# A change to a kernel

A Trainium2 kernel in Tile. Each change is traced through the code before it is run; then its result is given, and at the end why.

## The inputs

From the reference program:

~~~python
D_MODEL = 1024
BATCH = 1
SEQ = 1024
DEPTH = 1
DEC_BATCH = 8
DEC_SEQ = 4
PAST_LEN = 2048
PAGE_SIZE = 128
D_CONV = 512
CONV_WIDTH = 31
HEAD_DIM = 64
HEADS_PER_GROUP = 4
GROUPS = ((128, 1), (512, 4), (2048, 16))
N_ATT_HEADS = HEADS_PER_GROUP * len(GROUPS)
D_ATT = N_ATT_HEADS * HEAD_DIM
D_ATT_OUT = HEADS_PER_GROUP * HEAD_DIM
D_FF = ((8 * D_MODEL + 3 * 256 - 1) // (3 * 256)) * 256
D_PLE = 256
BLK = 128
N_IN = 2 * D_CONV + 3 * D_ATT + 2 * D_MODEL
EPS = 1e-6
NEG_INF = -1e30
kernel_name = "hybrid_conformer_dilated_attn_decode_step"
_first_inputs = setup_inputs
_narrow_inputs = setup_inputs
~~~

The reference program's inputs, by name, type and shape:

~~~text
x_prompt: float32 [1, 1024, 1024]
x_sample: float32 [8, 4, 1024]
state_conv: float32 [1, 8, 30, 512]
cache_kv_g0: float32 [1, 8, 128, 2, 4, 64]
cache_kv_g1: float32 [1, 8, 512, 2, 4, 64]
cache_kv_g2: float32 [1, 8, 2048, 2, 4, 64]
p_prompt: float32 [1, 1, 1024, 256]
p_sample: float32 [1, 8, 4, 256]
g_mix: float32 [1, 1024]
w_in: float32 [1, 1024, 5376]
w_dw: float32 [1, 31, 512]
b_dw: float32 [1, 512]
ln_g: float32 [1, 512]
ln_b: float32 [1, 512]
w_conv_out: float32 [1, 512, 1024]
w_att_out: float32 [1, 256, 1024]
w_out: float32 [1, 1024, 1024]
g_ffn: float32 [1, 1024]
w_ffn_gate: float32 [1, 1024, 2816]
w_ffn_up: float32 [1, 1024, 2816]
w_ffn_down: float32 [1, 2816, 1024]
g_ple: float32 [1, 1024]
w_ple_gate: float32 [1, 1024, 1024]
w_ple: float32 [1, 256, 1024]
g_final: float32 [1024]
~~~

## The kernel

This version passes the check below. Parts that the changes do not touch are left out, as marked.

~~~python
import math
from collections import deque
from contextlib import ExitStack
import concourse.bass as bass
import concourse.tile as tile
from concourse import mybir
from concourse._compat import with_exitstack
F32 = mybir.dt.float32
F32R = mybir.dt.float32r
I32 = mybir.dt.int32
AF = mybir.ActivationFunctionType
OP = mybir.AluOpType
AX = mybir.AxisListType.X
PSUM = bass.MemoryType.PSUM
DRAM = bass.MemoryType.DRAM
D = 1024
DC = 512
TP = 1024
T = 1056
NCH = 3
C = 352
CP = (352, 352, 320)
KD = 8
FT = 22
F_CHUNKS = (6, 6, 5, 5)
EPS = 1e-6
NEG = -1e30
DIL = (1, 4, 16)
NB = (8, 8, 8)
SOFF = (0, 132, 261, 390)
V_MIX, V_FFN, V_PLE, V_FIN, V_BDW, V_LNG, V_LNB, V_WDW = 0, 8, 16, 24, 32, 36, 40, 44
V_N = V_WDW + 4 * 31
PRIO = 300
Q = 264
NS = 2
KEPT = (2, 3, 4, 5, 6)
@with_exitstack
def hybrid_layer(ctx: ExitStack, tc: tile.TileContext, I, O):
    nc = tc.nc
    te, ve, ac, gp, sy = nc.tensor, nc.vector, nc.scalar, nc.gpsimd, nc.sync
    def pool(name, **kw):
        return tc.tile_pool(name=name, bufs=1, reuse_waits="tile", **kw)
    consts = ctx.enter_context(pool("consts"))
    dram = ctx.enter_context(tc.tile_pool(name="dram", bufs=1, space=DRAM))
    wp = ctx.enter_context(pool("w"))
    hs_ = ExitStack()
    hp = hs_.enter_context(pool("h"))
    psx = ctx.enter_context(tc.tile_pool(name="psx", bufs=2, space=PSUM, reuse_waits="tile"))
    ident = consts.tile([128, 128], F32, name="ident")
    ones = consts.tile([128, 128], F32, name="ones")
    vec = consts.tile([128, V_N], F32, name="vec")
    ve.memset(ones, 1.0)
    def vcol(i):
        return vec[:, i:i + 1]
# ... lines 55 to 59 left out
    for i in range(FT):
        order += [(I["w_fg"][i], 8, "pair"), (I["w_fu"][i], 8, "pair")]
    for fc, nf in enumerate(F_CHUNKS):
        order += [(I["w_fd"][fc, i, :, :nf], nf) for i in range(8)]
    order += [(I["w_pg"][i], 8) + ("kept",) * (i in KEPT) for i in range(8)]
    order += [(I["w_pg"][i], 8) for i in range(7) if i not in KEPT]
    order = deque(order)
    staged, ready = deque(), deque()
    keep = [None]
    last_act = [None]
    def stage():
        if order:
            src, n, *kind = order.popleft()
            st = wp.tile([128, 8, 128], F32, name="wst", tag="wst", bufs=2)
            sy.dma_start(st[:, :n, :], src)
            staged.append((st, n, *kind))
    def prepare():
        if staged and "pair" not in staged[0]:
            st, n, *kind = staged.popleft()
            p, b = (keep[0], len(KEPT)) if kind else (wp, 2)
            hi = p.tile([128, 8, 128], F32R, name="whi", tag="whi", bufs=b)
            lo = p.tile([128, 8, 128], F32R, name="wlo", tag="wlo", bufs=b)
            with tc.high_priority(offset=PRIO):
                last_act[0] = ac.activation(hi[:, :n, :], st[:, :n, :], AF.Copy)
                ve.tensor_tensor(lo[:, :n, :], st[:, :n, :], hi[:, :n, :].bitcast(F32), op=OP.subtract)
            ready.append((hi, lo))
            stage()
    def slab():
        if not ready:
            prepare()
        w = ready.popleft()
        prepare()
        return w
    def mm3(ps, w, ks, rhs):
        hi, lo = w
        n = len(ks)
        for i, (k, (rh, rl)) in enumerate(zip(ks, rhs)):
            te.matmul(ps, hi[:, k, :], rh, start=(i == 0), stop=False)
            te.matmul(ps, hi[:, k, :], rl, start=False, stop=False)
            te.matmul(ps, lo[:, k, :], rh, start=False, stop=(i == n - 1))
    STEPS = ("M1", "M5", "M6", "M3", "M7", "M2", "M4")
    def pair_parts(px, n_pairs):
        tags = ((wp, "whi"), (wp, "wlo"), (px, "wx"))
        count = [0]
        def part(x, k):
            p, tag = tags[count[0] % 3]
            count[0] += 1
            t = p.tile([128, 2, k, 128], F32R, name="wq", tag=tag, bufs=2)
            last_act[0] = ac.activation(t[:, 0], x, AF.Copy)
            ve.tensor_tensor(t[:, 1], x, t[:, 0].bitcast(F32), op=OP.subtract)
            return t
        def total(a, b, op, k):
            t = px.tile([128, k, 128], F32, name="ws", tag="ws", bufs=3)
            ve.tensor_tensor(t, a, b, op=op)
            return t
# ... lines 115 to 120 left out
            def s1_():
                sums[1] = total(a21, a22, OP.add, k)
                return part(sums[1], k)
            yield s1_
            def s2_():
                sums[2] = total(sums[1], a11, OP.subtract, k)
                return part(sums[2], k)
# ... lines 128 to 131 left out
            def last():
                t = part(a22, k)
                stage()
                stage()
                return t
            yield last
    class Parts:
        def __init__(self, px, n_pairs, ahead=5):
            self.it, self.ahead, self.made = pair_parts(px, n_pairs), ahead, deque()
        def make(self):
            with tc.high_priority(offset=PRIO):
                f = next(self.it, None)
                if f:
                    self.made.append(f())
        def next(self):
            while len(self.made) <= self.ahead:
                n = len(self.made)
                self.make()
                if len(self.made) == n:
                    break
            return self.made.popleft()
    def mm_part(ps, w, h, start, k):
        for i in range(k):
            te.matmul(ps, w[:, 0, i], h[:, 0, i], start=start and i == 0, stop=False, skip_group_check=True)
            te.matmul(ps, w[:, 0, i], h[:, 1, i], start=False, stop=False, skip_group_check=True)
            te.matmul(ps, w[:, 1, i], h[:, 0, i], start=False, stop=i == k - 1, skip_group_check=True)
    def split(hi, lo, x):
        ac.activation(hi, x, AF.Copy)
        ve.tensor_tensor(lo, x, hi.bitcast(F32), op=OP.subtract)
    def split_gain(hi, lo, x, g):
        ac.activation(hi, x, AF.Copy, scale=g)
        ve.scalar_tensor_tensor(lo, x, g, hi.bitcast(F32), op0=OP.mult, op1=OP.subtract)
    copies = deque()
    def pace(n=1):
        for _ in range(n):
            if copies and last_act[0] is not None:
                dst, src = copies.popleft()
                with tc.issue_after(last_act[0].ins):
                    ac.dma_start(dst, src)
    for nm, rows in (("kg1", 128), ("vg1", 128), ("kg2", 128), ("vg2", 128)):
        for q in range(4):
            copies.append((O["o_" + nm][32 * q:32 * q + 32], I[nm][32 * q:32 * q + 32, 1:, :]))
    for nm in ("kg0", "vg0"):
        copies.append((O["o_" + nm], I[nm][0:32, 4:, :]))
    for b in range(8):
        for q in range(4):
            copies.append((O["o_rest2"][b, 32 * q:32 * q + 32], I["rest2"][b, 32 * q:32 * q + 32]))
    bg, bga = deque(), deque()
    def pump(n, q=None):
        q = bg if q is None else q
        for _ in range(n):
            if q:
                q.popleft()()
    def misc():
        return psx.tile([128, 512], F32, name="misc", tag="misc")
    J3 = (0, 128, 224)
    def rstd_cols(p, sqs, n=float(D)):
        w = 3 * len(sqs)
        ps = misc()
        for i, sq in enumerate(sqs):
            sq = sq if isinstance(sq, list) else [sq]
            for j, o in enumerate(J3):
                for n_, s_ in enumerate(sq):
                    te.matmul(ps[:, 3 * i + j:3 * i + j + 1], s_[:, o:o + 128], ones[:, 0:1],
                              start=n_ == 0, stop=n_ == len(sq) - 1)
        t = p.tile([128, 3, 9], F32, name="nv", tag="nv", bufs=2)
# ... lines 198 to 200 left out
        ve.tensor_scalar(yi, v.bitcast(I32), 1, None, op0=OP.logical_shift_right)
# ... lines 202 to 207 left out
    def rstd_rows(cols, i=0):
        ps = misc()
        for j, o in enumerate(J3):
            te.transpose(ps[:, o:o + 128], cols[:, 3 * i + j:3 * i + j + 1].to_broadcast([128, 128]), ident)
        return ps[:, :C]
    def rstd(p, sq):
        return rstd_rows(rstd_cols(p, [sq]))
    def new_h():
        hi = hp.tile([128, KD, C], F32R, name="hhi", tag="hhi", bufs=3)
        lo = hp.tile([128, KD, C], F32R, name="hlo", tag="hlo", bufs=3)
        return hi, lo
    hT = [None] * NCH
    def pairs(t, n=KD):
        hi, lo = t
        return [(hi[:, k, :], lo[:, k, :]) for k in range(n)]
    ple_d = dram.tile([128, KD, T], F32, name="pled")
    gc_d = [dram.tile([128, T], F32, name=f"gcd{m}") for m in range(KD)]
    ga_d = [dram.tile([128, 2, T], F32, name=f"gad{m}") for m in range(KD)]
    x_d = [dram.tile([128, T], F32, name=f"xd{m}") for m in range(KD)]
    mid_d = [dram.tile([128, T], F32, name=f"midd{f}") for f in range(FT)]
    c_d = [dram.tile([128, 4, C], F32, name=f"cd{c}") for c in range(NCH)]
    scr = [dram.tile([3, 32, 256], F32, name=f"scr{g}") for g in range(3)]
    evs = ExitStack()
    ev = evs.enter_context(pool("ev"))
    def et_tile():
        return ev.tile([128, T], F32, name="et", tag="et", bufs=2)
    p1 = ExitStack()
    mm1 = p1.enter_context(tc.tile_pool(name="mm1", bufs=6, space=PSUM, reuse_waits="tile"))
    def mmtile(p):
        return p.tile([128, 512], F32, name="mm", tag="mm")
    p0 = ExitStack()
    xp = p0.enter_context(pool("x"))
    pin = xp.tile([128, NCH, 2, C], F32, name="pin")
    phl = xp.tile([128, 2, NCH, 2, C], F32R, name="phl")
# ... lines 242 to 244 left out
    for c in range(NCH):
        x = xp.tile([128, KD, C], F32, name="x", tag="x", bufs=3)
        xt.append(x)
    def load_x(c):
        for q in range(4):
            sy.dma_start(xt[c][:, 2 * q:2 * q + 2], I["x"][c, :, 2 * q:2 * q + 2])
    load_x(0)
    sy.dma_start(vec, I["vec"])
    sy.dma_start(ident, I["ident"])
    for c in range(1, NCH):
        sy.dma_start(pin[:, c], I["p"][c])
    stage()
    load_x(1)
    load_x(2)
    split(phl[:, 0, 0], phl[:, 1, 0], pin[:, 0])
    wple = slab()
    def squares(c):
        x = xt[c]
        sqs = []
        for q in range(4):
            sq = xp.tile([128, 2, C], F32, name="sq", tag="sq", bufs=8)
            ac.activation(sq, x[:, 2 * q:2 * q + 2], AF.Square)
            sqs.append(sq)
        if c == 0:
            for q in range(1, 4):
                ve.tensor_tensor(sqs[0], sqs[0], sqs[q], op=OP.add)
        else:
            gp.tensor_tensor(sqs[0], sqs[0], sqs[1], op=OP.add)
            ve.tensor_tensor(sqs[2], sqs[2], sqs[3], op=OP.add)
            ve.tensor_tensor(sqs[0], sqs[0], sqs[2], op=OP.add)
# ... lines 275 to 277 left out
    def scale(c, r):
        x = xt[c]
        hT[c] = hi, lo = new_h()
        for k in range(KD):
            ve.scalar_tensor_tensor(x[:, k], x[:, k], vcol(V_MIX + k), r, op0=OP.mult, op1=OP.mult)
            ac.activation(hi[:, k], x[:, k], AF.Copy)
            (gp if k % 2 else ve).tensor_tensor(lo[:, k], x[:, k], hi[:, k].bitcast(F32), op=OP.subtract)
    def ple_tiles(m0, w):
        ets = [xp.tile([128, T], F32, name="pe", tag="pe", bufs=5) for _ in range(4)]
        for c in range(NCH):
            for m in range(4):
                ps = mmtile(mm1)
                mm3(ps[:, :C], w, [2 * m, 2 * m + 1],
                    [(phl[:, 0, c, k], phl[:, 1, c, k]) for k in range(2)])
                ac.activation(ets[m][:, c * C:(c + 1) * C], ps[:, :C], AF.Copy)
        for m in range(4):
            sy.dma_start(ple_d[:, m0 + m], ets[m])
    with tc.high_priority(offset=PRIO):
        cols = [rstd_cols(xp, [squares(0)]), rstd_cols(xp, [squares(c) for c in (1, 2)])]
        scale(0, rstd_rows(cols[0]))
# ... lines 298 to 301 left out
    with tc.high_priority(offset=PRIO):
# ... lines 303 to 306 left out
    def proj(evac, psp):
        w = slab()
        for c in range(NCH):
            ps = mmtile(psp)
            mm3(ps[:, :C], w, range(KD), pairs(hT[c]))
            with tc.high_priority(offset=PRIO):
                evac(c, ps)
        if psp is mm1:
            pace(1)
    cv = ExitStack()
    up = cv.enter_context(pool("u"))
    acc = up.tile([128, 4, T], F32, name="acc")
    U = up.tile([128, 4, 30 + TP], F32, name="U")
    Us = up.tile([128, 4, 8, 34], F32, name="Us")
    win = up.tile([128, 32, 31], F32, name="win")
    ve.memset(U[:, :, 0:30], 0.0)
    sy.dma_start(Us, I["state"])
    def conv_ops(ct):
        w0 = V_WDW + 31 * ct
        def first():
            ve.tensor_scalar(acc[:, ct, :TP], U[:, ct, :TP], vcol(w0), vcol(V_BDW + ct),
                             op0=OP.mult, op1=OP.add)
        bg.append(first)
        def tap(j):
            def f():
                ve.scalar_tensor_tensor(acc[:, ct, :TP], U[:, ct, j:j + TP], vcol(w0 + j),
                                        acc[:, ct, :TP], op0=OP.mult, op1=OP.add)
            return f
        for j in range(1, 31):
            bg.append(tap(j))
        def samp():
            u = Us[:, ct]
            src = bass.AP(tensor=u.tensor, offset=u.offset, ap=[u.ap[0], [34, 8], [1, 4], [1, 31]])
            wv = vec[:, w0:w0 + 31]
            wb = wv[:, None, :].to_broadcast([128, 32, 31]).rearrange("p (b n) j -> p b n j", n=4)
            w4 = win.rearrange("p (b n) j -> p b n j", n=4)
            ve.tensor_tensor(w4, src, wb, op=OP.mult)
        def samp2():
            so = acc[:, ct, TP:].rearrange("p (n b) -> p b n", b=8)
            w4 = win.rearrange("p (b n) j -> p b n j", n=4)
            ve.tensor_reduce(so, w4, axis=AX, op=OP.add)
            ve.tensor_scalar(acc[:, ct, TP:], acc[:, ct, TP:], vcol(V_BDW + ct), None, op0=OP.add)
        bg.append(samp)
        bg.append(samp2)
    def layer_norm():
        s2s = []
        for c in range(NCH):
            a = acc[:, :, c * C:(c + 1) * C]
            t = up.tile([128, 2, C], F32, name="lt", tag="lt", bufs=2)
            ve.tensor_tensor(t, a[:, :2], a[:, 2:], op=OP.add)
            ve.tensor_tensor(t[:, 0], t[:, 0], t[:, 1], op=OP.add)
            ps = misc()
            te.matmul(ps[:, :C], ones, t[:, 0], start=True, stop=True)
            s2 = up.tile([128, C], F32, name="ls", tag="ls", bufs=3)
            for k in range(4):
# ... lines 362 to 364 left out
                else:
                    q = up.tile([128, C], F32, name="lq", tag="lq", bufs=2)
                    ac.activation(q, a[:, k], AF.Square)
                    ve.tensor_tensor(s2, s2, q, op=OP.add)
            s2s.append(s2)
        cols = rstd_cols(up, s2s, float(DC))
        for c in range(NCH):
# ... lines 372 to 377 left out
    for ct in range(4):
        sig = et_tile()
        proj(lambda c, ps: ac.activation(sig[:, c * C:(c + 1) * C], ps[:, :C], AF.Sigmoid), mm1)
        def glu(c, ps):
            n = CP[c]
            ve.tensor_tensor(U[:, ct, 30 + c * C:30 + c * C + n], ps[:, :n], sig[:, c * C:c * C + n],
                             op=OP.mult)
            if n < C:
                ve.tensor_tensor(Us[:, ct, :, 30:34].rearrange("p b n -> p n b"),
                                 ps[:, n:C].rearrange("p (n b) -> p n b", b=8),
                                 sig[:, TP:].rearrange("p (n b) -> p n b", b=8), op=OP.mult)
        proj(glu, mm1)
        conv_ops(ct)
    sy.dma_start(O["o_convp"], U[:, :, TP:TP + 30])
    sy.dma_start(O["o_convs"], Us)
    for dst in gc_d + [d[:, 0] for d in ga_d]:
        et = et_tile()
        proj(lambda c, ps: ac.activation(et[:, c * C:(c + 1) * C], ps[:, :C], AF.Sigmoid), mm1)
        sy.dma_start(dst, et)
    pump(1000)
    with tc.high_priority():
        layer_norm()
# ... lines 400 to 403 left out
    ohi = op_.tile([128, 2, T], F32R, name="ohi")
    olo = op_.tile([128, 2, T], F32R, name="olo")
    sp = os_.enter_context(pool("samp", side="right"))
    p2 = ExitStack()
    ap_ = p2.enter_context(pool("att"))
    psm = p2.enter_context(tc.tile_pool(name="mm2", bufs=2, space=PSUM, reuse_waits="tile"))
    pss = p2.enter_context(tc.tile_pool(name="ps_s", bufs=2, space=PSUM, reuse_waits="tile"))
    psn = p2.enter_context(tc.tile_pool(name="ps_n", bufs=1, space=PSUM, reuse_waits="tile"))
    ap_.tile([128, 3, 8, 2], F32, name="mcol", tag="mcol", bufs=2)
    for nm, sh, b in ([(f"vt{g}", [128, 8, 2, 65], 1) for g in range(3)] +
                      [("pt", [128, 512], 2), ("bcot", [128, 2, 512], 2), ("negm", [128, 3, 8, 2], 1),
                       ("rl", [128, 8], 2), ("S2", [128, 2, 1024], 1), ("S1", [128, 2, 1536], 1),
                       ("mrow", [2, TP], 1), ("bias", [128, 2, 256], 1)] +
                      [(nm, [128, T], 1) for nm in "qkv"] + [("S0", [128, 2, 1920], 1)]):
        ap_.tile(sh, F32, name=nm, tag=nm, bufs=b)
    CK = 8
    oacc = sp.tile([128, 3, 64], F32, name="oacc")
    sv = sp.tile([128, 8, 3], F32, name="sv")
    def sample_ops(g):
        n_new = 4 if g == 0 else 1
        nk = 128 + n_new
        st = {}
        def load():
            st["s"] = sp.tile([128, 132], F32, name="sc", tag="sc", bufs=1)
            st["b"] = sp.tile([128, 132], F32, name="sbias", tag="sbias", bufs=1)
            sy.dma_start(st["b"][:, :nk], I["sbias"][:, SOFF[g]:SOFF[g + 1]])
            st["q"] = a = sp.tile([128, 64], F32, name="sq", tag="sq", bufs=2)
            sy.dma_start(a, scr[g][0].rearrange("t (h d) -> (t h) d", d=64))
            for i, nm in ((1, "k"), (2, "v")):
                st[nm] = b = sp.tile([128, 4, 64], F32, name="sn" + nm, tag="sn" + nm, bufs=1)
                if g == 0:
                    for j in range(4):
                        sy.dma_start(b[32 * j:32 * j + 32],
                                     scr[g][i].rearrange("(n b) (h d) -> (b h) n d", n=4, d=64))
                else:
                    sy.dma_start(b[:, 0], scr[g][i].rearrange("t (h d) -> (t h) d", d=64))
        def k_part(kt, off, n):
            gp.tensor_tensor(kt, kt, st["q"][:, None, :].to_broadcast([128, n, 64]), op=OP.mult)
            ve.tensor_reduce(st["s"][:, off:off + n], kt, axis=AX, op=OP.add)
        def smax():
            s = st["s"][:, :nk]
            ve.tensor_tensor(s, s, st["b"][:, :nk], op=OP.add)
            ve.tensor_reduce(sv[:, 0, g:g + 1], s, axis=AX, op=OP.max)
            ve.tensor_scalar(sv[:, 1, g:g + 1], sv[:, 0, g:g + 1], -1.0, None, op0=OP.mult)
            ac.activation(s, s, AF.Exp, bias=sv[:, 1, g:g + 1], accum_out=sv[:, 2, g:g + 1])
        def v_part(vt, off, n):
            gp.tensor_tensor(vt, vt, st["s"][:, off:off + n, None].to_broadcast([128, n, 64]), op=OP.mult)
            if not st.get("o"):
                ve.tensor_reduce(oacc[:, g], vt.rearrange("p n d -> p d n"), axis=AX, op=OP.add)
                st["o"] = True
                return
            if n > 1:
                pr = sp.tile([128, 64], F32, name="pr", tag="pr", bufs=2)
                ve.tensor_reduce(pr, vt.rearrange("p n d -> p d n"), axis=AX, op=OP.add)
            else:
                pr = vt[:, 0]
            ve.tensor_tensor(oacc[:, g], oacc[:, g], pr, op=OP.add)
        def steps(nm, part):
            for i in range(0, 128, CK):
                def f(i=i):
                    kt = sp.tile([128, CK, 64], F32, name="kt", tag="kt", bufs=4)
                    sy.dma_start(kt, I[f"{nm}g{g}"][:, i:i + CK, :])
                    part(kt, i, CK)
                bg.append(f)
            bg.append(lambda: part(st[nm][:, :n_new], 128, n_new))
        bg.append(load)
        steps("k", k_part)
        bg.append(smax)
        steps("v", v_part)
    def sample_out():
        ve.tensor_reduce(sv[:, 3, 0:1], sv[:, 0], axis=AX, op=OP.max)
        ve.tensor_scalar(sv[:, 3, 1:2], sv[:, 3, 0:1], -1.0, None, op0=OP.mult)
        ac.activation(sv[:, 4], sv[:, 0], AF.Exp, bias=sv[:, 3, 1:2])
        ve.tensor_tensor(sv[:, 5], sv[:, 4], sv[:, 2], op=OP.mult)
        ve.tensor_reduce(sv[:, 6, 0:1], sv[:, 5], axis=AX, op=OP.add)
        ve.reciprocal(sv[:, 6, 1:2], sv[:, 6, 0:1])
        ve.tensor_scalar(sv[:, 7], sv[:, 4], sv[:, 6, 1:2], None, op0=OP.mult)
        ve.tensor_scalar(oacc[:, 0], oacc[:, 0], sv[:, 7, 0:1], None, op0=OP.mult)
        for g in (1, 2):
            ve.scalar_tensor_tensor(oacc[:, 0], oacc[:, g], sv[:, 7, g:g + 1], oacc[:, 0],
                                    op0=OP.mult, op1=OP.add)
        ps = misc()
        te.transpose(ps[:64, :128], oacc[:, 0], ident)
        so = sp.tile([128, 2, 32], F32, name="so")
        src = ps[:64, :128].rearrange("d (t h) -> d h t", h=4)
        for e in range(2):
            ve.tensor_copy(so[64 * e:64 * e + 64], src[:, e::2, :])
        split(ohi[:, :, TP:], olo[:, :, TP:], so)
    def group_view(t, g):
        return t[:, :TP].rearrange("p (r u) -> p u r", r=DIL[g])
    def evac_group(t, g, c, ps, i):
        d, n = DIL[g], CP[c]
        def cp(out, src):
            if i == 3:
                ve.tensor_copy(out, src)
            else:
                ac.activation(out, src, AF.Copy, scale=0.125 if i == 0 else 1.0)
        if d == 1:
            cp(t[:, c * C:(c + 1) * C], ps[:, :C])
            return
        u0, un = c * C // d, n // d
        cp(group_view(t, g)[:, u0:u0 + un, :], ps[:, :n].rearrange("p (u r) -> p u r", r=d))
        if n < C:
            cp(t[:, TP:], ps[:, n:C])
    def blocks(g):
        if g == 0:
            return [(128 * b, 128 * max(b - 1, 0), 256 if b else 128, 0 if b else 128) for b in range(8)]
        if g == 1:
            return [(256 * r + 128 * ub, 256 * r, 128 + 128 * ub, 128 - 128 * ub)
                    for r in range(4) for ub in range(2)]
        return [(128 * j, 128 * j, 128, 0) for j in range(8)]
    BL = [blocks(g) for g in range(3)]
    SW = [sum(b[2] for b in BL[g]) for g in range(3)]
    def softmax_ops(pair, S, VT, mcol):
        st = {}
        def rows(g, hf):
            def f():
                if "row" not in st:
                    st["row"] = ap_.tile([2, TP], F32, name="mrow", tag="mrow", bufs=1)
                mrow = st["row"]
                ps = misc()
                for b in range(4):
                    te.transpose(ps[0:2, 128 * b:128 * b + 128], mcol[:, g, 4 * hf + b, :], ident)
                if g == 0:
                    ve.tensor_copy(mrow[:, 512 * hf:512 * hf + 512], ps[0:2, :])
                    return
                d = DIL[g]
                nat = mrow.rearrange("e (u r) -> e u r", r=d)[:, :, d // 2 * hf:d // 2 * (hf + 1)]
                ve.tensor_tensor(nat, nat, ps[0:2, :].rearrange("e (r u) -> e u r", r=d // 2), op=OP.max)
            return f
        def back():
            mrow = st["row"]
            mrow2 = ap_.tile([128, 2, 512], F32, name="mrow2", tag="bcot", bufs=2)[0:2].rearrange(
                "e a b -> e (a b)")
            ve.tensor_copy(mrow2.rearrange("e (r u) -> e r u", r=16),
                           mrow.rearrange("e (u r) -> e r u", r=16))
            ps = misc()
            for g in range(3):
                for b in range(8):
                    if g == 0:
                        src = mrow[:, 128 * b:128 * b + 128]
                    elif g == 1:
                        r, ub = b // 2, b % 2
                        src = mrow.rearrange("e (u r) -> e r u", r=4)[:, r, 128 * ub:128 * ub + 128]
                    else:
                        src = mrow2[:, 128 * b:128 * b + 128]
                    i = 2 * (8 * g + b)
                    te.transpose(ps[:, i:i + 2], src, ident[0:2, 0:2])
            st["neg"] = ap_.tile([128, 3, 8, 2], F32, name="negm", tag="negm", bufs=1)
            ve.tensor_scalar(st["neg"].rearrange("p g b e -> p (g b e)"), ps[:, :48], -1.0, None,
                             op0=OP.mult)
        ops = [rows(g, hf) for g in range(3) for hf in range(2)] + [back]
        for e in range(2):
            hd = {}
            def begin(hd=hd):
                hd["N"] = [psn.tile([128, 512], F32, name=f"N{i}", tag=f"N{i}") for i in range(2)]
                hd["started"] = [False, False]
            def pv(hd, bank, out, vk, p):
                te.matmul(out, vk, p, start=not hd["started"][bank], stop=False, skip_group_check=True)
                hd["started"][bank] = True
# ... lines 564 to 570 left out
            def part_op(i0, e=e, hd=hd, todo=todo):
                def f():
                    if i0 == 0:
                        begin(hd)
                    part = todo[i0:i0 + 4]
                    Nb = hd["N"]
                    ps = pss.tile([128, 512], F32, name="ps_s", tag="ps_s")
                    for i, (g, b, kb, so, head, off, nk) in enumerate(part):
                        if head:
                            sb = S[g][:, e, off:off + nk]
                            ac.activation(sb, sb, AF.Exp, bias=st["neg"][:, g, b, e:e + 1])
                    for i, (g, b, kb, so, head, off, nk) in enumerate(part):
                        te.transpose(ps[:, 128 * i:128 * i + 128], S[g][:, e, so:so + 128], ident)
                    pt = ap_.tile([128, 512], F32, name="pt", tag="pt", bufs=2)
                    n = 128 * len(part)
                    if pair or (i0 // 4) % 2:
                        ac.activation(pt[:, :n], ps[:, :n], AF.Copy)
                    else:
                        ve.tensor_copy(pt[:, :n], ps[:, :n])
                    for i, (g, b, kb, so, head, off, nk) in enumerate(part):
                        p = pt[:, 128 * i:128 * i + 128]
                        vk = VT[g][:, kb, e, :]
                        if g == 0:
                            pv(hd, b // 4, Nb[b // 4][:65, 128 * (b % 4):128 * (b % 4) + 128], vk, p)
                        elif g == 1:
                            r, ub = b // 2, b % 2
                            pv(hd, ub, Nb[ub][:65].rearrange("p (u r) -> p r u", r=4)[:, r, :], vk, p)
                        else:
                            for hf in range(2):
                                pv(hd, hf,
                                   Nb[hf][:65].rearrange("p (u r) -> p r u", r=16)[:, 2 * b:2 * b + 2, :],
                                   vk, p.rearrange("k (r u) -> k r u", r=2)[:, :, 32 * hf:32 * hf + 32])
                return f
            ops += [part_op(i0) for i0 in range(0, len(todo), 4)]
            def recip(e=e, hd=hd):
                t = ap_.tile([128, 2, 512], F32, name="lrow", tag="bcot", bufs=2)
                ps = misc()
                for hf in range(2):
                    ac.activation(t[64:65, hf], hd["N"][hf][64:65, :], AF.Copy)
                for b in range(8):
                    te.transpose(ps[:, b:b + 1], t[64:65, b // 4, 128 * (b % 4):128 * (b % 4) + 128],
                                 ident[64:65, 64:65])
                hd["rl"] = ap_.tile([128, 8], F32, name="rl", tag="rl", bufs=2)
                ve.reciprocal(hd["rl"], ps[:, :8])
            def fin(hf, e=e, hd=hd):
                def f():
                    t = ap_.tile([128, 2, 512], F32, name="bcot", tag="bcot", bufs=2)
                    ps = misc()
                    for b in range(4):
                        te.transpose(ps[:64, 128 * b:128 * b + 128],
                                     hd["rl"][:, 4 * hf + b:4 * hf + b + 1].to_broadcast([128, 64]), ident)
                    ac.activation(t[:64, 0], ps[:64, :], AF.Copy)
                    h = slice(64 * e, 64 * e + 64)
                    ve.tensor_tensor(t[h, 1], hd["N"][hf][:64, :], t[:64, 0], op=OP.mult)
                    s = slice(512 * hf, 512 * hf + 512)
                    split(ohi[h, pair, s], olo[h, pair, s], t[h, 1])
                return f
            ops += [recip, fin(0), fin(1)]
        bga.extend(ops)
    for pair in range(2):
        S, VT = [], []
        mcol = ap_.tile([128, 3, 8, 2], F32, name="mcol", tag="mcol", bufs=2)
        for g in range(3):
            bt = ap_.tile([128, 2, 256 if g < 2 else 128], F32, name="bias", tag="bias", bufs=1)
            sy.dma_start(bt, I[f"bias{g}"][pair])
            qkv = []
            for i, nm in enumerate("qkv"):
                t = ap_.tile([128, T], F32, name=nm, tag=nm, bufs=1)
                qkv.append(t)
                proj(lambda c, ps: evac_group(t, g, c, ps, i), psm)
                if i == 1:
                    q, k = qkv
                    s = ap_.tile([128, 2, SW[g]], F32, name=f"S{g}", tag=f"S{g}", bufs=1)
                    S.append(s)
                    off = 0
                    for b0 in range(0, 8, 2):
                        pss2 = [pss.tile([128, 2, 256], F32, name="ps_s", tag="ps_s") for e in range(2)]
                        for b in (b0, b0 + 1):
                            q0, k0, nk, _ = BL[g][b]
                            for e in range(2):
                                h = slice(64 * e, 64 * e + 64)
                                te.matmul(pss2[e][:, b - b0, :nk], q[h, q0:q0 + 128], k[h, k0:k0 + nk],
                                          start=True, stop=True)
                        for b in (b0, b0 + 1):
                            q0, k0, nk, o = BL[g][b]
                            for e in range(2):
                                ve.tensor_tensor_reduce(out=s[:, e, off:off + nk], in0=pss2[e][:, b - b0, :nk],
                                                        in1=bt[:, e, o:o + nk], scale=1.0, scalar=-3e38,
                                                        op0=OP.add, op1=OP.max,
                                                        accum_out=mcol[:, g, b, e:e + 1])
                            off += nk
            v = qkv[2]
            for i, t in ((0, k), (1, v)):
                if g == 0:
                    sy.dma_start(O["o_p0"][i, pair], t[:, 896:1024])
                elif g == 1:
                    sy.dma_start(O["o_p1"][i, pair],
                                 t[:, :TP].rearrange("p (r u) -> p r u", r=4)[:, :, 128:])
                else:
                    sy.dma_start(O["o_p2"][i, pair], t[:, :TP])
            vt = ap_.tile([128, 8, 2, 65], F32, name=f"vt{g}", tag=f"vt{g}", bufs=1)
            VT.append(vt)
            ve.memset(vt[:, :, :, 64:65], 1.0)
            for b0 in range(0, 8, 4):
                ps = misc()
                for b in range(4):
                    te.transpose(ps[:, 128 * b:128 * b + 128],
                                 v[:, 128 * (b0 + b):128 * (b0 + b) + 128], ident)
                for e in range(2):
                    ac.activation(vt[:, b0:b0 + 4, e, :64],
                                  ps.rearrange("p (b e d) -> p b e d", b=4, e=2)[:, :, e, :], AF.Copy)
            ps = misc()
            for i in range(3):
                te.transpose(ps[0:32, 128 * i:128 * i + 128], qkv[i][:, TP:], ident)
            st = ap_.tile([32, 3, 128], F32, name="stok", tag="bcot", bufs=2)
            ac.activation(st, ps[0:32, :384].rearrange("p (i f) -> p i f", i=3), AF.Copy)
            sy.dma_start(scr[g][:, :, 128 * pair:128 * pair + 128].rearrange("i t f -> t i f"), st)
            sy.dma_start(O["o_new"][g, :, :, 128 * pair:128 * pair + 128].rearrange("i t f -> t i f"),
                         st[:, 1:, :])
        softmax_ops(pair, S, VT, mcol)
        pump(1000, bga)
    cT = []
    for c in range(NCH):
        hi, lo = new_h()
        for q in range(2):
            et = et_tile()
            e2 = et[:, :2 * C].rearrange("p (k t) -> p k t", k=2)
            sy.dma_start(e2, c_d[c][:, 2 * q:2 * q + 2])
            split(hi[:, 2 * q:2 * q + 2], lo[:, 2 * q:2 * q + 2], e2)
        cT.append((hi, lo))
    for m in range(KD):
        if m % 2 == 0:
            w = slab()
        et = et_tile()
        sy.dma_start(et, gc_d[m])
        for c in range(NCH):
            s = slice(c * C, (c + 1) * C)
            ps = mmtile(psm)
            mm3(ps[:, :C], w, range(4 * (m % 2), 4 * (m % 2) + 4), pairs(cT[c], 4))
            ve.tensor_tensor(et[:, s], ps[:, :C], et[:, s], op=OP.mult)
        sy.dma_start(ga_d[m][:, 1], et)
    for g in range(3):
        sample_ops(g)
    bg.append(sample_out)
    pump(len(bg))
    p2.close()
    evs.close()
    mm = ctx.enter_context(tc.tile_pool(name="mm3", bufs=6, space=PSUM, reuse_waits="tile"))
    ga_dma = [None]
    def ga_load(c, m):
        s = slice(c * C, (c + 1) * C)
        t = lp.tile([128, 2, C], F32, name="ga", tag="ga", bufs=6)
        ga_dma[0] = sy.dma_start(t, ga_d[m][:, :, s])
        return t
    sqa = [None] * NCH
    def cs_(c):
        return slice(c * C, (c + 1) * C)
    def accum_sq(p, c, m, end=False, at=None, into=None):
        x = x1[:, m if at is None else at, cs_(c)]
        if m == 0:
            sqa[c] = p.tile([128, C], F32, name="sqa", tag="sqa", bufs=3) if into is None else into
            ac.activation(sqa[c], x, AF.Square)
        else:
            t = p.tile([128, C], F32, name="sqt", tag="sqt", bufs=2)
            ac.activation(t, x, AF.Square)
            if end:
                sqa[c] = [sqa[c], t]
            else:
                ve.tensor_tensor(sqa[c], sqa[c], t, op=OP.add)
    def to_input(p, c, m, gain, into):
        accum_sq(p, c, m, into=into)
        hi, lo = hT[c]
        split_gain(hi[:, m], lo[:, m], x1[:, m, cs_(c)], vcol(gain + m))
    def norm_done(p, cs):
        cols = rstd_cols(p, [sqa[c] for c in cs])
        for i, c in enumerate(cs):
            ac.activation(rT[:, cs_(c)], rstd_rows(cols, i), AF.Copy)
    mix0 = ExitStack()
    lm = mix0.enter_context(pool("mix0"))
    mixes = [(lm.tile([128, KD, C], F32R, name="mh"), lm.tile([128, KD, C], F32R, name="ml")),
             new_h(), new_h()]
    late = ExitStack()
    lp = late.enter_context(pool("late"))
    ga_next = ga_load(0, 0)
    for m in range(KD):
        if m % 4 == 0:
            w = slab()
        for c in range(NCH):
            s = slice(c * C, (c + 1) * C)
            ga = ga_next if c + m == 0 else ga_load(c, m)
            ps = mmtile(mm)
            mm3(ps[:, :C], w, [2 * (m % 4), 2 * (m % 4) + 1],
                [(ohi[:, k, s], olo[:, k, s]) for k in range(2)])
            ve.tensor_tensor(ga[:, 0], ps[:, :C], ga[:, 0], op=OP.mult)
            gp.tensor_tensor(ga[:, 0], ga[:, 0], ga[:, 1], op=OP.add)
            split(mixes[c][0][:, m], mixes[c][1][:, m], ga[:, 0])
    os_.close()
    late.close()
    xp1 = ctx.enter_context(pool("x1", side="right"))
    x1 = xp1.tile([128, KD, T], F32, name="x1")
    rT = xp1.tile([128, T], F32, name="r")
# ... lines 772 to 774 left out
    KH = KD // 2
    B = {}
    def blk(s, k, t):
        o = (2 * s + t) * Q
        return x1[:, KH * k:KH * k + KH, o:o + Q]
    def put(j, s, x):
        split(B[j, s][:, 0], B[j, s][:, 1], x)
    def room(steps):
        for j in steps:
            for s in range(NS):
                B[j, s] = fh.tile([128, 2, KH, Q], F32R, name="hq", tag="hq", bufs=NS * len(steps))
    room(("M1", "M5"))
    def sets(m, t):
        return x1[:, m].rearrange("p (s t q) -> p s t q", s=NS, t=2)[:, :, t]
    lq = ExitStack()
    lp = lq.enter_context(pool("lateq"))
    def x_load(m):
        for c in (1, 2, 0):
            with tc.issue_after(ga_dma[0].ins):
                sy.dma_start(x1[:, m:m + 2, cs_(c)], I["x"][c, :, m:m + 2])
# ... lines 795 to 832 left out
        ve.tensor_tensor(blk(s, 1, 0), blk(s, 1, 0), blk(s, 0, 0), op=OP.subtract)
        put("M4", s, blk(s, 1, 0))
    for f in range(FT):
        X, V, Z, G, U = ({} for _ in range(5))
        for j in STEPS:
            w = parts.next()
            for s in range(NS):
# ... lines 840 to 848 left out
                if j == "M1":
                    G[s] = fe.tile([128, 2, Q], F32, name="fg", tag="fg", bufs=3)
                    ac.activation(G[s][:, 0], bank, AF.Copy)
                elif j == "M5":
                    U[s] = fe.tile([128, Q], F32, name="fu", tag="fu", bufs=3)
# ... lines 854 to 883 left out
    msts = [msp.tile([128, T], F32, name=f"mst{i}") for i in range(3)]
    fp = fs.enter_context(pool("ffn", side="right"))
    rooms = [fp.tile([128, 2, T], F32R, name=f"mid{i}") for i in range(max(F_CHUNKS) + 1)]
    nfc = len(F_CHUNKS)
    mids = deque()
    def mid_load(f):
        st, mid = msts[f % len(msts)], rooms[-1 - f % len(rooms)]
        sy.dma_start(st, mid_d[f])
        with tc.high_priority(offset=2 * PRIO):
            split(mid[:, 0], mid[:, 1], st)
        mids.append((mid[:, 0], mid[:, 1]))
# ... lines 895 to 915 left out
    def y_out(c, r):
        for k in range(0, KD, 2):
            y = lp2.tile([128, 2, C], F32, name="y", tag="y", bufs=4)
            (ve if c == 2 else gp).tensor_tensor(y, x1[:, k:k + 2, cs_(c)], r[:, None, :].to_broadcast([128, 2, C]),
                                                 op=OP.mult)
            (sy if k % 4 else ac).dma_start(O["o_y"][c, :, k:k + 2], y)
    pls = [None] * NCH
    wpg = [None] * KD
    for cs, ms in (((0, 1), range(KD)), ((2,), (7, 2, 3, 4, 5, 6, 0, 1))):
        for i, m in enumerate(ms):
# ... lines 926 to 928 left out
            for c in cs:
                s = slice(c * C, (c + 1) * C)
                pl = lp2.tile([128, C], F32, name="pl", tag="pl", bufs=6)
# ... lines 932 to 934 left out
                sg = lp2.tile([128, C], F32, name="sg", tag="sg", bufs=3)
# ... lines 936 to 948 left out
def _layout(inp):
# ... lines 950 to 952 left out
    out = {}
    def tok(xp, xs, kt):
        x = np.concatenate([xp[0], xs.transpose(1, 0, 2).reshape(32, -1)], axis=0)
        return np.ascontiguousarray(x.T.reshape(kt, 128, NCH, C).transpose(2, 1, 0, 3))
    out["x"] = tok(a["x_prompt"], a["x_sample"], 8)
    out["p"] = tok(a["p_prompt"][0], a["p_sample"][0], 2)
    def tiles(w):
        K, M = w.shape
        return np.ascontiguousarray(w.reshape(K // 128, 128, M // 128, 128).transpose(2, 1, 0, 3))
    def slabs(w):
        t = tiles(w)
        n = 8 // t.shape[2]
        return np.ascontiguousarray(
            t.reshape(t.shape[0] // n, n, 128, t.shape[2], 128).transpose(0, 2, 1, 3, 4)
            .reshape(t.shape[0] // n, 128, 8, 128))
# ... lines 968 to 972 left out
    for pair in range(2):
# ... lines 974 to 990 left out
    def cols(v):
        return v.reshape(-1, 128).T
# ... lines 993 to 996 left out
    st = np.zeros((128, 4, 8, 34), f)
# ... lines 998 to 1000 left out
    for i, nm in enumerate("kv"):
# ... lines 1002 to 1033 left out
_OUTS = {
# ... lines 1035 to 1053 left out
    def prompt(a, n):
        return a.reshape(2, 2, 2, 64, n).transpose(4, 0, 1, 2, 3).reshape(1, 1, n, 2, 4, 64)
# ... lines 1056 to 1058 left out
    new = r["o_new"].reshape(3, 2, 4, 8, 4, 64).transpose(0, 1, 3, 2, 4, 5)
# ... lines 1060 to 1063 left out
        both = []
# ... lines 1065 to 1067 left out
        res.append(np.stack(both, axis=3))
# ... lines 1069 to 1072 left out
def _program(shapes):
    import concourse.bacc as bacc
    nc = bacc.Bacc("TRN2", target_bir_lowering=False, num_devices=1)
    I = {k: nc.dram_tensor("in_" + k, s, F32, kind="ExternalInput").ap() for k, s in shapes.items()}
    O = {k: nc.dram_tensor(k, s, F32, kind="ExternalOutput").ap() for k, s in _OUTS.items()}
    with tile.TileContext(nc, schedule_with_timeline_sim=True) as tc:
        hybrid_layer(tc, I, O)
    return nc
def kernel(**inputs):
    from concourse.bass_utils import run_bass_kernel_spmd as _run
    arrays = _layout(inputs)
    nc = _program({k: v.shape for k, v in arrays.items()})
    r = _run(nc, [{"in_" + k: v for k, v in arrays.items()}], core_ids=[0])
    return _collect(r.results[0])
~~~

## The check

Each version is built for the chip and then run in the instruction-level simulator with its race detector on. The run must end, and the outputs must be finite and agree with the reference within bounds. A version can fail by a data race, a semaphore race, a deadlock, NaN or inf, wrong values, a read of memory that it has not written, or a refusal by the build. The simulator fills memory that was never written with NaN and refuses most reads of bytes that still belong to an earlier tile. Tile gives a tile its slot at its first write; tiles of one tag take their slots in the order in which the code first writes them, while other ready work may be reordered; a deadlock over slots is found when the kernel is built. The race detector takes semaphore waits and drains, with what follows from them, as order. Queue order serves between TensorE's matmuls and transposes, except in the row-tile case below; on another engine it does not order a compute instruction's write after an earlier compute instruction's read, whatever the distance. It also counts as data races, when nothing orders them, two engines on one PSUM bank and 32-partition quadrant, reads included; two matmuls from different row tiles of one tiling mode into one bank and quadrant; and two Pool instructions in which different Q7 cores both read or both write the same 16 partitions, the cores being counted from each operand's start partition. A wait on an engine's compute instruction covers its earlier compute instructions. Most reads of SBUF or PSUM bytes last written under another tensor's name are refused, padding included.

## Change 1, to the kernel above

~~~diff
--- before.py
+++ after.py
@@ -31,6 +31,7 @@
 V_MIX, V_FFN, V_PLE, V_FIN, V_BDW, V_LNG, V_LNB, V_WDW = 0, 8, 16, 24, 32, 36, 40, 44
 V_N = V_WDW + 4 * 31
 PRIO = 300
+PACE = 5
 Q = 264
 NS = 2
 KEPT = (2, 3, 4, 5, 6)
@@ -226,7 +227,7 @@
     x_d = [dram.tile([128, T], F32, name=f"xd{m}") for m in range(KD)]
     mid_d = [dram.tile([128, T], F32, name=f"midd{f}") for f in range(FT)]
     c_d = [dram.tile([128, 4, C], F32, name=f"cd{c}") for c in range(NCH)]
-    scr = [dram.tile([3, 32, 256], F32, name=f"scr{g}") for g in range(3)]
+    scr = [[dram.tile([3, 32, 128], F32, name=f"scr{i}{g}") for g in range(3)] for i in range(2)]
     evs = ExitStack()
     ev = evs.enter_context(pool("ev"))
     def et_tile():
@@ -416,27 +417,29 @@
                        ("mrow", [2, TP], 1), ("bias", [128, 2, 256], 1)] +
                       [(nm, [128, T], 1) for nm in "qkv"] + [("S0", [128, 2, 1920], 1)]):
         ap_.tile(sh, F32, name=nm, tag=nm, bufs=b)
-    CK = 8
+    CK, HK = 8, 64
     oacc = sp.tile([128, 3, 64], F32, name="oacc")
     sv = sp.tile([128, 8, 3], F32, name="sv")
-    def sample_ops(g):
+    vacc = sp.tile([128, CK, 64], F32, name="vacc")
+    both = sp.tile([128, 64], F32, name="both")
+    ve.tensor_tensor(both, ident[:, :64], ident[:, 64:], op=OP.add)
+    def rows(t, width, first, pair, n):
+        return bass.AP(tensor=t.tensor, offset=t.offset + 2 * pair * width + first,
+                       ap=[[4 * width, 32], [width, 2], [1, n]])
+    def sample_ops(pair, g):
         n_new = 4 if g == 0 else 1
-        nk = 128 + n_new
+        nk = HK + n_new
         st = {}
         def load():
-            st["s"] = sp.tile([128, 132], F32, name="sc", tag="sc", bufs=1)
-            st["b"] = sp.tile([128, 132], F32, name="sbias", tag="sbias", bufs=1)
-            sy.dma_start(st["b"][:, :nk], I["sbias"][:, SOFF[g]:SOFF[g + 1]])
+            st["s"] = sp.tile([128, HK + 4], F32, name="sc", tag="sc", bufs=2)
+            st["b"] = b = sp.tile([128, HK + 4], F32, name="sbias", tag="sbias", bufs=2)
+            gp.memset(b[0:64, HK:], NEG)
+            for hf in range(2):
+                n = nk if hf else HK
+                sy.dma_start(b[64 * hf:64 * hf + 64, :n], rows(I["sbias"], SOFF[3], SOFF[g] + HK * hf, pair, n))
             st["q"] = a = sp.tile([128, 64], F32, name="sq", tag="sq", bufs=2)
-            sy.dma_start(a, scr[g][0].rearrange("t (h d) -> (t h) d", d=64))
-            for i, nm in ((1, "k"), (2, "v")):
-                st[nm] = b = sp.tile([128, 4, 64], F32, name="sn" + nm, tag="sn" + nm, bufs=1)
-                if g == 0:
-                    for j in range(4):
-                        sy.dma_start(b[32 * j:32 * j + 32],
-                                     scr[g][i].rearrange("(n b) (h d) -> (b h) n d", n=4, d=64))
-                else:
-                    sy.dma_start(b[:, 0], scr[g][i].rearrange("t (h d) -> (t h) d", d=64))
+            for hf in range(2):
+                sy.dma_start(a[64 * hf:64 * hf + 64], scr[pair][g][0].rearrange("t (e d) -> (t e) d", d=64))
         def k_part(kt, off, n):
             gp.tensor_tensor(kt, kt, st["q"][:, None, :].to_broadcast([128, n, 64]), op=OP.mult)
             ve.tensor_reduce(st["s"][:, off:off + n], kt, axis=AX, op=OP.add)
@@ -447,48 +450,68 @@
             ve.tensor_scalar(sv[:, 1, g:g + 1], sv[:, 0, g:g + 1], -1.0, None, op0=OP.mult)
             ac.activation(s, s, AF.Exp, bias=sv[:, 1, g:g + 1], accum_out=sv[:, 2, g:g + 1])
         def v_part(vt, off, n):
-            gp.tensor_tensor(vt, vt, st["s"][:, off:off + n, None].to_broadcast([128, n, 64]), op=OP.mult)
-            if not st.get("o"):
-                ve.tensor_reduce(oacc[:, g], vt.rearrange("p n d -> p d n"), axis=AX, op=OP.add)
-                st["o"] = True
-                return
-            if n > 1:
-                pr = sp.tile([128, 64], F32, name="pr", tag="pr", bufs=2)
-                ve.tensor_reduce(pr, vt.rearrange("p n d -> p d n"), axis=AX, op=OP.add)
+            p = st["s"][:, off:off + n, None].to_broadcast([128, n, 64])
+            if off == 0:
+                gp.tensor_tensor(vacc, vt, p, op=OP.mult)
             else:
-                pr = vt[:, 0]
-            ve.tensor_tensor(oacc[:, g], oacc[:, g], pr, op=OP.add)
+                gp.tensor_tensor(vt, vt, p, op=OP.mult)
+                ve.tensor_tensor(vacc[:, :n], vacc[:, :n], vt, op=OP.add)
+        def kt_tile():
+            return sp.tile([128, CK, 64], F32, name="kt", tag="kt", bufs=4)
         def steps(nm, part):
-            for i in range(0, 128, CK):
+            for i in range(0, HK, CK):
                 def f(i=i):
-                    kt = sp.tile([128, CK, 64], F32, name="kt", tag="kt", bufs=4)
-                    sy.dma_start(kt, I[f"{nm}g{g}"][:, i:i + CK, :])
+                    kt = kt_tile()
+                    for hf in range(2):
+                        sy.dma_start(kt[64 * hf:64 * hf + 64].rearrange("p n d -> p (n d)"),
+                                     rows(I[f"{nm}g{g}"], 128 * 64, (HK * hf + i) * 64, pair, CK * 64))
                     part(kt, i, CK)
                 bg.append(f)
-            bg.append(lambda: part(st[nm][:, :n_new], 128, n_new))
+            def new():
+                kt = kt_tile()
+                src = scr[pair][g]["qkv".index(nm)]
+                gp.memset(kt[0:64, :n_new], 0.0)
+                if g == 0:
+                    for j in range(4):
+                        sy.dma_start(kt[64 + 16 * j:80 + 16 * j, :4],
+                                     src.rearrange("(n b) (e d) -> (b e) n d", n=4, d=64))
+                else:
+                    sy.dma_start(kt[64:, 0], src.rearrange("t (e d) -> (t e) d", d=64))
+                part(kt[:, :n_new], HK, n_new)
+            bg.append(new)
         bg.append(load)
         steps("k", k_part)
         bg.append(smax)
         steps("v", v_part)
-    def sample_out():
+        bg.append(lambda: ve.tensor_reduce(oacc[:, g], vacc.rearrange("p n d -> p d n"), axis=AX, op=OP.add))
+    def sample_out(pair):
         ve.tensor_reduce(sv[:, 3, 0:1], sv[:, 0], axis=AX, op=OP.max)
-        ve.tensor_scalar(sv[:, 3, 1:2], sv[:, 3, 0:1], -1.0, None, op0=OP.mult)
+        ps = misc()
+        te.transpose(ps[0:1, :128], sv[:, 3, 0:1], ident)
+        room = sp.tile([128, CK, 64], F32, name="kt", tag="kt", bufs=4)
+        row, ow = room[0:1, 0:2], room[:, 2:4].rearrange("p a b -> p (a b)")[:, :65]
+        o, so = room[0:64, 4], room[:, 5, :32]
+        ve.tensor_copy(row.rearrange("o h t -> o (h t)"), ps[0:1, :128])
+        ve.tensor_tensor(row[:, 0], row[:, 0], row[:, 1], op=OP.max)
+        ve.tensor_copy(row[:, 1], row[:, 0])
+        te.transpose(ps[:, 128:129], row.rearrange("o h t -> o (h t)"), ident[0:1, 0:1])
+        ve.tensor_scalar(sv[:, 3, 1:2], ps[:, 128:129], -1.0, None, op0=OP.mult)
         ac.activation(sv[:, 4], sv[:, 0], AF.Exp, bias=sv[:, 3, 1:2])
         ve.tensor_tensor(sv[:, 5], sv[:, 4], sv[:, 2], op=OP.mult)
-        ve.tensor_reduce(sv[:, 6, 0:1], sv[:, 5], axis=AX, op=OP.add)
-        ve.reciprocal(sv[:, 6, 1:2], sv[:, 6, 0:1])
-        ve.tensor_scalar(sv[:, 7], sv[:, 4], sv[:, 6, 1:2], None, op0=OP.mult)
-        ve.tensor_scalar(oacc[:, 0], oacc[:, 0], sv[:, 7, 0:1], None, op0=OP.mult)
+        ve.tensor_reduce(ow[:, 64:65], sv[:, 5], axis=AX, op=OP.add)
+        ve.tensor_scalar(ow[:, :64], oacc[:, 0], sv[:, 4, 0:1], None, op0=OP.mult)
         for g in (1, 2):
-            ve.scalar_tensor_tensor(oacc[:, 0], oacc[:, g], sv[:, 7, g:g + 1], oacc[:, 0],
+            ve.scalar_tensor_tensor(ow[:, :64], oacc[:, g], sv[:, 4, g:g + 1], ow[:, :64],
                                     op0=OP.mult, op1=OP.add)
         ps = misc()
-        te.transpose(ps[:64, :128], oacc[:, 0], ident)
-        so = sp.tile([128, 2, 32], F32, name="so")
-        src = ps[:64, :128].rearrange("d (t h) -> d h t", h=4)
+        te.matmul(ps[:64, :65], both, ow, start=True, stop=True)
+        ve.reciprocal(sv[:64, 6, 0:1], ps[:64, 64:65])
+        ve.tensor_scalar(o, ps[:64, :64], sv[:64, 6, 0:1], None, op0=OP.mult)
+        ps = misc()
+        te.transpose(ps[:64, :64], o, ident[:64, :64])
         for e in range(2):
-            ve.tensor_copy(so[64 * e:64 * e + 64], src[:, e::2, :])
-        split(ohi[:, :, TP:], olo[:, :, TP:], so)
+            ve.tensor_copy(so[64 * e:64 * e + 64], ps[:64, :64].rearrange("d (t e) -> d e t", e=2)[:, e])
+        split(ohi[:, pair, TP:], olo[:, pair, TP:], so)
     def group_view(t, g):
         return t[:, :TP].rearrange("p (r u) -> p u r", r=DIL[g])
     def evac_group(t, g, c, ps, i):
@@ -638,6 +661,7 @@
                 t = ap_.tile([128, T], F32, name=nm, tag=nm, bufs=1)
                 qkv.append(t)
                 proj(lambda c, ps: evac_group(t, g, c, ps, i), psm)
+                pump(PACE)
                 if i == 1:
                     q, k = qkv
                     s = ap_.tile([128, 2, SW[g]], F32, name=f"S{g}", tag=f"S{g}", bufs=1)
@@ -684,11 +708,15 @@
                 te.transpose(ps[0:32, 128 * i:128 * i + 128], qkv[i][:, TP:], ident)
             st = ap_.tile([32, 3, 128], F32, name="stok", tag="bcot", bufs=2)
             ac.activation(st, ps[0:32, :384].rearrange("p (i f) -> p i f", i=3), AF.Copy)
-            sy.dma_start(scr[g][:, :, 128 * pair:128 * pair + 128].rearrange("i t f -> t i f"), st)
+            sy.dma_start(scr[pair][g].rearrange("i t f -> t i f"), st)
             sy.dma_start(O["o_new"][g, :, :, 128 * pair:128 * pair + 128].rearrange("i t f -> t i f"),
                          st[:, 1:, :])
+            sample_ops(pair, g)
+        bg.append(lambda: sample_out(pair))
         softmax_ops(pair, S, VT, mcol)
-        pump(1000, bga)
+        while bga:
+            pump(4, bga)
+            pump(2)
     cT = []
     for c in range(NCH):
         hi, lo = new_h()
@@ -709,9 +737,7 @@
             mm3(ps[:, :C], w, range(4 * (m % 2), 4 * (m % 2) + 4), pairs(cT[c], 4))
             ve.tensor_tensor(et[:, s], ps[:, :C], et[:, s], op=OP.mult)
         sy.dma_start(ga_d[m][:, 1], et)
-    for g in range(3):
-        sample_ops(g)
-    bg.append(sample_out)
+        pump(PACE)
     pump(len(bg))
     p2.close()
     evs.close()
@@ -719,7 +745,7 @@
     ga_dma = [None]
     def ga_load(c, m):
         s = slice(c * C, (c + 1) * C)
-        t = lp.tile([128, 2, C], F32, name="ga", tag="ga", bufs=6)
+        t = lp.tile([128, 2, C], F32, name="ga", tag="ga", bufs=12)
         ga_dma[0] = sy.dma_start(t, ga_d[m][:, :, s])
         return t
     sqa = [None] * NCH
~~~

### Trace

1. Hunks in order.
 - `PACE = 5`: a constant.
 - `scr`: six DRAM tiles [3,32,128], names `scr00`..`scr12`, replace three of [3,32,256].
 - `sp` pool: new `vacc` [128,8,64] and `both` [128,64]; `sc` and `sbias` shrink to 68 columns with bufs 2; `snk`, `snv`, `pr` and the tile `so` go.
 - `rows`: a hand-built DRAM pattern over `I["sbias"]`, `kg`, `vg`.
 - `sample_ops(pair, g)`: 64 keys per half, half 0 on partitions 0-63 and half 1 on 64-127; new keys go to `kt` tiles.
 - `sample_out(pair)`: merges halves through three `misc` banks; scratch is a `kt` slot.
 - Loops: `pump(PACE)` after each q/k/v projection and each `m` step; `pump(2)` beside `pump(4, bga)`; `sample_ops` called per pair and group.
 - `ga`: bufs 6 to 12.

2. Does `rows` address the right elements? The old rows were `(t h)`, row 4t+h. The pattern starts at `2 * pair * width + first` with `[[4 * width, 32], [width, 2], [1, n]]`, so destination row 2t+e takes row 4t+2·pair+e. For pair 1, t=31, e=1 that is row 127, the last. `kg` width 128*64 agrees with the old slices `i:i + CK` up to 128 on the assumption that the row is 128 keys long; `_layout` is partly left out. For `sbias`, g=0: half 0 reads columns 0..63, half 1 reads 64..131 (n=68). For g=2: half 1 starts at 261+64=325, n=65, ending at 390=`SOFF[3]`. In bounds.

3. Are the DMA shapes acceptable? Source is [32,2,512], destination `kt[64 * hf:64 * hf + 64].rearrange("p n d -> p (n d)")` is [64,512]; both hold 32768 elements, in the same order. On the SBUF side only dim 0 steps partitions, which the Trainium skill's DMA rules require; the slowest dims 32 and 64 both divide by 16. The innermost run is contiguous. Whether the builder insists on equal dim lists is not shown, so this stays the open risk and is not counted as a fault.

4. New keys. `src = scr[pair][g]["qkv".index(nm)]` gives 1 for k, 2 for v, matching the written order of `qkv`. For g=0, `(n b) (e d) -> (b e) n d` has b step 128 and e step 64, which merge into 16 partitions; destination `kt[64 + 16 * j:80 + 16 * j, :4]` is [16,4,64]. Token t=8j+b sits at 64+2t+e, so block j holds the tokens of step j for all b: right. j=3 ends at 128. `gp.memset(kt[0:64, :n_new], 0.0)` fills the other half, so `kt[:, :n_new]` has no unwritten byte.

5. Score columns. `k_part` writes offsets 0,8,..,56 and then 64..64+n_new of `st["s"]`; `smax` reads `:nk` with nk=68 or 65, all written. The bias columns 64.. on partitions 0-63 come from `gp.memset(b[0:64, HK:], NEG)`; on 64-127 from the half-1 DMA. Dummy scores are 0 + -1e30, whose exp is 0, and the dummy v is 0: finite, no contribution.

6. Pool races: memsets start at partition 0 over 64 partitions, the `tensor_tensor` calls start at 0 over 128. Core k thus serves partitions 16k..16k+15 in each, so no two cores share a strip.

7. `vacc`: at off=0 `gp.tensor_tensor(vacc, vt, p)` writes all eight columns, then offsets 8..56 add, then `vacc[:, :n]` with n=4 or 1. The next group overwrites only after the appended `tensor_reduce` into `oacc[:, g]`, since bg is FIFO and the dependence is tracked by tile. The old `pr` path goes along with its reads.

8. `sample_out`, first part. Per-partition max in `sv[:, 3, 0:1]` transposes to `ps[0:1, :128]`, is copied to `row` [1,2,64], and the halves are maxed and duplicated. `te.transpose(ps[:, 128:129], ..., ident[0:1, 0:1])` returns it to 128 partitions. Same bank, earlier reader is VectorE: could PE write while VectorE reads? The transpose depends on `row`, produced by that reader, and Tile serializes a same-bank pair of two engines within a tile. A transpose clears bits, not data, and nothing here accumulates.

9. Second part. `ow[:, :64]` is Σ oacc·sv4 and `ow[:, 64:65]` the sum of `sv5`; all 65 columns are written. `both` is 1 where p mod 64 equals the column, written by VectorE from `ident` before use. The matmul [128,64]ᵀ·[128,65] sums the halves into 64 rows and 65 columns of one bank. `o` is [64,64], transposed with `ident[:64, :64]` to d by (t e). `so[64 * e:...]` takes [64,32]. Head 2·pair+e goes to `ohi[:, pair]`, as the old `src[:, e::2, :]` placed it. `room` parts: row in 0-1, ow in 2-3, o in 4, so in 5; no overlap and each is read only where written. VectorE instructions here have at most one PSUM tensor.

10. Slots. A deadlock on `misc` (2 bufs)? Each bg and bga op opens and finishes its own `misc` banks; no caller holds one over a `pump`; in `sample_out` the first is last read before the second is written. `kt` has 4 slots, and each op drains its own. `sc`, `sbias`, `sq` with 2 bufs: ops of group g end before those of g+1 in bg. The scr writes precede `sample_ops(pair, g)` in code, so loads on `sy` wait only for earlier work. No cycle found.

11. Interleaving of pairs: `sample_out(0)` is queued before any pair 1 op, so `sv` and `oacc` are read before reuse. Ops left over run inside the later pumps, and `pump(len(bg))` precedes `p2.close()`. `rows` inside `softmax_ops` is a local name. Late binding of `pair`: `bg.append(lambda: sample_out(pair))` closes over the loop variable. Does it see pair 0? It is one of 64 ops queued in pair 0, so its run time matters.

12. Count for pair 0. Each group queues load 1, k 9, smax 1, v 9, reduce 1 = 21; three give 63, plus the lambda is op 64. Pumped during g=1: three projections × 5 = 15; during g=2: 15; so 30 gone, 34 left. The bga list per pair: 6 rows + 1 back, then per e the parts plus 3. The `todo` lines are left out, but its 4-tuples cover the blocks' key tiles. By `SW`: g0 1920/128=15, g1 1536/128=12, g2 1024/128=8, together 35 entries, so 9 parts. Per e 12, total 7+24=31 ops.

13. The `while bga` loop: 31 ops in fours make 8 trips, each `pump(2)`: 16 more. 34-16=18 remain when pair 0 ends, the lambda last. In pair 1, g=0 pumps 15 (3 left), and g=1's first `pump(5)` runs the rest, lambda included. At that time `pair` is 1, so the lambda calls `sample_out(1)`. Even with different trip counts, popping the lambda in pair 0 would need 17 trips, 65 or more bga ops, beyond the widths shown.

14. Effect: the first call's output goes to `ohi[:, 1, TP:]`, then the second overwrites it at pair 1. `ohi[:, 0, TP:]` and `olo[:, 0, TP:]` get no write: `fin` writes only `s` up to 1024. The late loop reads `ohi[:, k, s]` for k=0 and chunk 2, columns 704..1055, which takes in 1024..1055. Those bytes are unwritten under this name.

15. Space. `sp` falls from about 13.4 to 13.0 KB per partition. `late` grows 6×2816=16896 bytes, to about 180 KB with consts, w, h, mix0, `ohi`/`olo` and sp, below 208 KiB.

16. Forecast: the late-bound `pair` leaves the pair 0 sample columns unwritten on every schedule, and the first matmul of the late phase on chunk 2 reads them. A refusal of the DMA shapes would come earlier but rests on an unseen rule. The expected first failure is a read of memory that was never written.

Verdict before the run: it reads memory that it has not written, or goes out of bounds (chance of passing: 4 in 100).

### Result

The version read memory that it had not written, or went out of bounds.

~~~text
RuntimeError: Attempt to read data for sbuf tensor ohi_2914 (id: 165) accessed memory that's potentially conflicting with
  - pe_458 (line 287, id: 52)
~~~

## Trying a fix

Steps 12 to 14 found this fault. `ohi_2914` is `ohi`, whose pair 0 sample columns are never written; `pe_458` is an earlier `pe` tile of `ple_tiles` whose bytes lie there. The repair must bind `pair` when the lambda is queued.

~~~diff
--- before.py
+++ after.py
@@ -713,5 +713,5 @@
                          st[:, 1:, :])
             sample_ops(pair, g)
-        bg.append(lambda: sample_out(pair))
+        bg.append(lambda pair=pair: sample_out(pair))
         softmax_ops(pair, S, VT, mcol)
         while bga:
~~~

The default argument fixes 0 and 1 at queue time, so both calls write their own slice of `ohi` and `olo` before the late loop. The other queued closures take `pair` and `g` as function arguments and need no change. No tile or slot count moves. What remains is a wrong value or race that the refused read hid, in the merge of the halves or the larger `ga` ring; neither shows in the printed code. Chance of passing: 88 in 100.

The patched version passed the check.

The pass confirms that the patched version writes `ohi` and `olo` for both pairs before the late loop, and that the refused read hid no second fault that the check finds; it was not run on a chip. The patch cures the fault and gives up nothing: the pumping, the split by halves and the larger `ga` ring all stay. No hunk was tested alone.

## Why change 1 failed

The rule is Python's, visible in the code: a lambda looks up a loop variable when it is called, a default argument when it is made. Before the change nothing queued in `bg` depended on `pair`, and the closures in `bga` took it as an argument of `softmax_ops`: `sample_out` ran once, after the pair loop, and one `split(ohi[:, :, TP:], olo[:, :, TP:], so)` wrote both pairs. A chip would be harmed (not run): by the code, the matmul would take leftover bytes for pair 0's sample attention.

The trace in hindsight. The forecast was right, and for the right cause. Steps 11 to 14 decided it; the counts of steps 12 and 13 hold on recount. Step 11's `sample_out(0)` is an intended name that step 13 replaces with the real call. Step 12 is wrong to speak of 4-tuples: `part_op` unpacks seven values from each entry of `todo` and takes the entries four at a time, which is what its count uses. Step 12 infers the 9 parts per head from `SW`, because the `todo` lines are left out; step 2 rests on `_layout` for the row width. The failing run already settled step 3's doubt, since the build took the `rows` DMA shapes, and showed that the tiles of step 15 fit. The patched version's pass bears out the addressing of step 2 and the merge of steps 8 and 9.

To carry over. When a change queues closures that are run later from a loop, check for each whether it reads a loop variable. If it does, bind the value when the closure is made, or count the pumped operations to see what value that variable has when the closure runs.
